# A change to a kernel

A Trainium2 kernel in raw Bass. Each change is traced through the code before it is run; then its result is given, and at the end why.

## The inputs

From the reference program:

~~~python
D_MODEL = 1024
BATCH = 1
SEQ = 1024
DEPTH = 1
DEC_BATCH = 8
DEC_SEQ = 1
PAST_LEN = 8192
PAGE_SIZE = 128
GLA_HEADS = 4
GLA_DK = 64
GLA_DV = 128
GLA_LOWRANK = 16
GLA_TAU = 16.0
GLA_CHUNK = 64
GLA_QK = GLA_HEADS * GLA_DK
GLA_V = GLA_HEADS * GLA_DV
ML_HEADS = 4
ML_D = 128
ML_CHUNK = 64
ML_W = ML_HEADS * ML_D
S5_GROUP = 16
S5_GROUPS = 32
S5_P = 64
S5_WIDTH = S5_GROUP * S5_GROUPS
MEM_LEN = 256
X_HEADS = 4
X_DH = D_MODEL // X_HEADS
D_FF = 2816
CONV_W = 3
EPS = 1e-6
NEG_BIG = -1e30
IN_SPLIT_SIZES = (GLA_QK, GLA_QK, GLA_V, GLA_V, GLA_LOWRANK,
                  ML_W, ML_W, ML_W, ML_W, ML_HEADS, ML_HEADS,
                  S5_WIDTH, D_MODEL, D_MODEL, D_MODEL)
W_IN_COLS = sum(IN_SPLIT_SIZES)
kernel_name = 'hybrid_gla_mlstm_s5_decoder_step'
~~~

The reference program's inputs, by name, type and shape:

~~~text
x_prompt: float32 [1, 1024, 1024]
x_sample: float32 [8, 1, 1024]
mem_prompt: float32 [1, 256, 1024]
cache_mem_k: float32 [1, 8, 256, 4, 256]
cache_mem_v: float32 [1, 8, 256, 4, 256]
state_gla: float32 [1, 8, 4, 64, 128]
state_mlstm_c: float32 [1, 8, 4, 128, 128]
state_mlstm_n: float32 [1, 8, 4, 128]
state_mlstm_m: float32 [1, 8, 4]
state_s5_re: float32 [1, 8, 32, 64]
state_s5_im: float32 [1, 8, 32, 64]
state_ffn_conv: float32 [1, 8, 2, 5632]
norm_mix: float32 [1, 1024]
w_in: float32 [1, 1024, 7192]
w_gla_alpha: float32 [1, 16, 256]
b_gla_alpha: float32 [1, 256]
gla_head_norm: float32 [1, 512]
b_mlstm_i: float32 [1, 4]
b_mlstm_f: float32 [1, 4]
mlstm_head_norm: float32 [1, 512]
s5_lam_re: float32 [1, 32, 64]
s5_lam_im: float32 [1, 32, 64]
s5_log_dt: float32 [1, 32]
s5_b_re: float32 [1, 32, 64, 16]
s5_b_im: float32 [1, 32, 64, 16]
s5_c_re: float32 [1, 32, 16, 64]
s5_c_im: float32 [1, 32, 16, 64]
s5_d: float32 [1, 512]
s5_w_glu: float32 [1, 512, 512]
w_branch_a: float32 [1, 512, 1024]
w_branch_b: float32 [1, 512, 1024]
w_branch_c: float32 [1, 512, 1024]
w_out: float32 [1, 1024, 1024]
norm_cross: float32 [1, 1024]
norm_mem: float32 [1, 1024]
w_cq: float32 [1, 1024, 1024]
w_ck: float32 [1, 1024, 1024]
w_cv: float32 [1, 1024, 1024]
w_co: float32 [1, 1024, 1024]
norm_ffn: float32 [1, 1024]
w_ffn_up: float32 [1, 1024, 5632]
ffn_conv_w: float32 [1, 3, 5632]
ffn_conv_b: float32 [1, 5632]
w_ffn_down: float32 [1, 2816, 1024]
norm_final: float32 [1024]
~~~

## The kernel

This version passes the check below. Parts that the changes do not touch are left out, as marked.

~~~python
import concourse.bass as bass
from concourse import mybir
from contextlib import ExitStack
import math
import numpy as np
F32 = mybir.dt.float32
F32R = mybir.dt.float32r
U8 = mybir.dt.uint8
ACT = mybir.ActivationFunctionType
ALU = mybir.AluOpType
AX = mybir.AxisListType
D = 1024
T = 1024
B = 8
N = T + B
TG, NTG = 344, 3
KT = D // 128
CH, NCH = 128, T // 128
FF = 2816
NF = FF // 128
# ... lines 21 to 35 left out
SL_FFN = SL_OUT + 24
N_SLABS = SL_FFN + 6 * (NF // 2)
# ... lines 38 to 42 left out
G_OUT = G_GATE + 24
G_CQ, G_CO = G_OUT + 8, G_OUT + 16
G_FFN = G_OUT + 24
# ... lines 46 to 49 left out
O_WH = O_WRAW + 8192
O_WL = O_WH + 8192
O_WPL = O_WL + 8192
O_TMP = O_WPL + N * 4
O_RB = O_TMP + 2 * N * 4
# ... lines 55 to 67 left out
FILL_SLAB = list(range(SL_MQ, SL_MQ + 8)) + list(range(SL_GQ, SL_GQ + 8)) + list(range(SL_Z, SL_Z + 24))
# ... lines 69 to 71 left out
class Steps:
# ... lines 73 to 76 left out
        self.i, self.per, self.first = i, per, self.n
# ... lines 78 to 80 left out
    def link(self, ins):
        self.n = self.n + 1
        ins.then_inc(self.sem, 1)
        self.eng.wait_ge(self.sem, self.n if self.i is None else self.i * self.per + self.n)
        return ins
def counts(*steps):
    return lambda name, times: (times - 1) * len(steps) + steps.index(name) + 1
def program(nc, I, O):
    ctx = ExitStack()
    with ctx:
        def sem(name):
            return ctx.enter_context(nc.semaphore(name))
        def at(name, shape, off, dt=F32):
            return nc.alloc_sbuf_tensor_at(name, shape, dt, offset=off)
        ctx.enter_context(nc.sbuf_tensor("fence", [128, (229344 - BASE) // 4], F32))
        ps = ctx.enter_context(nc.psum_tensor("ps", [128, 8, 512], F32))
# ... lines 97 to 99 left out
        WH = at("WH", [128, 2, 8, 128], O_WH, F32R)
        WL = at("WL", [128, 2, 8, 128], O_WL, F32R)
# ... lines 102 to 104 left out
        RB = at("RB", [128, N], O_RB)
        GT = at("GT", [128, N], O_GT)
# ... lines 107 to 113 left out
        CF = cst("CF", [128, 5, 128])
        IDENT, MASKNEG, ONES, PSW = (CF[:, k, :] for k in (0, 2, 3, 4))
        SHIFT = CF[:, 0:2, :].rearrange("p a i -> p (a i)")
        LVL = cst("LVL", [128, LEVELS, 128], U8, 1)
        SC = cst("SC", [128, 64])
        GAIN = SC[:, 0:40].rearrange("p (a b) -> p a b", b=8)
        BALPHA, GLAN, MLN, S5D = SC[:, 40:42], SC[:, 42:46], SC[:, 46:50], SC[:, 50:54]
        SGN, EPSC, BIF, NSGN = SC[:, 54:55], SC[:, 55:56], SC[:, 56:57], SC[:, 57:58]
        WALPHA = cst("WALPHA", [16, 256])
        NRM = cst("NRM", [128, 16])
        def area(name, shape, first, dt=F32):
            assert first + math.prod(shape[1:]) <= ARENA, (name, first + math.prod(shape[1:]), ARENA)
            return at(name, shape, O_ARENA + 4 * first, dt)
        def acc(slot):
            return ps[:, 3 * slot:3 * slot + 3, 0:TG]
        def t3(ap):
            return ap.rearrange("p (a b) -> p a b", b=TG)
# ... lines 131 to 134 left out
        w_hi, w_lo = sem("w_hi"), sem("w_lo")
        wp_loaded = [sem("wp_loaded0"), sem("wp_loaded1")]
        acc_ready, acc_free = sem("acc_ready"), [sem("acc_free0"), sem("acc_free1")]
        sq_ready, norm_dve, norm_pe, norm_act = sem("sq_ready"), sem("norm_dve"), sem("norm_pe"), sem("norm_act")
        norm_tail, norm_rb = sem("norm_tail"), sem("norm_rb")
        xn_ready, xh_ready, xl_ready = sem("xn_ready"), sem("xh_ready"), sem("xl_ready")
        act_step, dve_step = sem("act_step"), sem("dve_step")
        block = ctx.enter_context(nc.Block())
        def evacuated(eng, groups):
            eng.wait_ge(acc_free[0], (groups + 1) // 2)
            eng.wait_ge(acc_free[1], groups // 2)
        def sp_weights(sp):
# ... lines 147 to 150 left out
            first = FILL_SLAB[-1] + 5
# ... lines 152 to 230 left out
        def act_project(act, n0, g0, count, dst, z0, scale=1.0):
            def one(n, g, slot, gslot, z, half):
                act.wait_ge(acc_ready, g + 1)
                nc.scalar.activation(t3(dst[:, bass.ts(z, N)]), acc(gslot), ACT.Copy,
                                     scale=scale).then_inc(acc_free[gslot], 1)
# ... lines 236 to 267 left out
        SS = GT
        def act_square(act, done, count, tile, slot, width):
            if done is not None:
                act.wait_ge(norm_dve, done)
            nc.scalar.activation(TMP[:, slot, 0:width], tile, ACT.Square).then_inc(sq_ready, 1)
        def dve_sum(dve, count, first, slot, width, before):
            dve.wait_ge(sq_ready, count + 1)
            if first:
                nc.vector.tensor_copy(SS[:, 0:width], TMP[:, slot, 0:width]).then_inc(norm_dve, 1)
            else:
                dve.wait_ge(norm_dve, before)
                nc.vector.tensor_tensor(SS[:, 0:width], SS[:, 0:width], TMP[:, slot, 0:width],
                                        ALU.add).then_inc(norm_dve, 1)
# ... lines 281 to 286 left out
        def pe_norm(pe, k, width, groups):
            pe.wait_ge(norm_dve, 9 * k + 8)
            last_col = [] if width == MEM else [(8, N - 128)]
            for c, first in [(c, 128 * c) for c in range(min(width, T) // 128)] + last_col:
                last = pe.matmul(ps[:, 6, c:c + 1], SS[:, first:first + 128], ONES[:, 0:1], start=True, stop=True)
            last.then_inc(norm_pe, 1)
            evacuated(pe, groups)
            pe.wait_ge(norm_dve, 9 * k + 9)
            for t in range(-(-width // TG)):
                c = slice(t * TG, min((t + 1) * TG, width))
                last = pe.matmul(ps[:, t, 0:c.stop - c.start], ONES, SS[:, c], start=True, stop=True)
            last.then_inc(norm_pe, 1)
        def act_norm(act, k, ks, width, hi=None):
            cols = 2 if width == MEM else 9
            act.wait_ge(norm_pe, 2 * k + 1)
            nc.scalar.activation(NRM[:, 0:cols], ps[:, 6, 0:cols], ACT.Sqrt, bias=EPSC,
                                 scale=1.0 / D).then_inc(norm_act, 1)
            act.wait_ge(norm_pe, 2 * k + 2)
            o, p = (t3(RB[:, :]), acc(0)) if width == N else (RB[:, 0:width], ps[:, 0, 0:width])
            nc.scalar.activation(o, p, ACT.Copy).then_inc(norm_act, 1)
            if hi is not None:
                act_round(act, k, hi, width)
# ... lines 309 to 312 left out
        def dve_norm_diag(dve, st, k, width):
            cols = 2 if width == MEM else 9
            dve.wait_ge(norm_act, 2 * k + 1)
            st.link(nc.vector.reciprocal(NRM[:, 0:cols], NRM[:, 0:cols]))
            if width == N:
                st.link(nc.vector.tensor_scalar(SS[:, T:N], IDENT[:, 120:128], NRM[:, 8:9], None, ALU.mult))
            c = min(width, T) // 128
            nc.vector.tensor_tensor(SS[:, 0:c * 128].rearrange("p (c i) -> p c i", i=128),
                                    IDENT.unsqueeze(1).to_broadcast([128, c, 128]),
                                    NRM[:, 0:c].unsqueeze(2).to_broadcast([128, c, 128]), ALU.mult).then_inc(norm_dve, 1)
            dve.wait_ge(norm_act, 2 * k + 2)
# ... lines 324 to 405 left out
        def pe_mem(pe):
# ... lines 407 to 415 left out
            with pe.Fori(0, 3) as i:
                for s in range(2):
                    pe.wait_ge(acc_free[s], i + 1)
# ... lines 419 to 421 left out
            for f in range(2):
                pe.wait_ge(acc_free[f], 4)
                for j in range(4 * f, 4 * f + 4):
                    pe.wait_ge(w_lo, SL_CV + j + 1)
# ... lines 426 to 434 left out
                    last.then_inc(acc_ready if j % 4 == 3 else v_step, 1)
# ... lines 436 to 607 left out
        def pool_s5(pool, st):
# ... lines 609 to 614 left out
            pool.dma_start(O["s5_state"], SOUT[:]).then_inc(s5_stored, 16)
# ... lines 616 to 620 left out
        def act_s5(act):
            for q in range(4):
# ... lines 623 to 648 left out
                nc.scalar.activation(BT2[:, :, 0:64], two(5)[:, :, 64:128], ACT.Copy, scale=-1.0).then_inc(s5_act, 1)
# ... lines 650 to 673 left out
        def dve_s5(dve, st):
# ... lines 675 to 679 left out
            for q in range(4):
# ... lines 681 to 693 left out
                nc.vector.tensor_tensor_scan(flat(EP[:, :, :]), flat(HST[:, :, :]), flat(T4[:, 0]), 0.0,
                                             ALU.mult, ALU.add).then_inc(s5_scan, 1)
# ... lines 696 to 731 left out
        def pe_s5(pe):
            evacuated(pe, G_SU + 4)
            for q in range(4):
# ... lines 735 to 763 left out
                pe.transpose(ps[0:8, 7, 128:256], SUT[:, q, T:N], IDENT).then_inc(s5_pe, 1)
# ... lines 765 to 805 left out
                pe.transpose(ps[:, 7, 0:8], USS2[:, :], IDENT[0:8, 0:8]).then_inc(s5_pe, 1)
        YC = area("YC", [128, 4, N], 8256)
        glu_in, glu_sig, glu_out, yc_stored = sem("glu_in"), sem("glu_sig"), sem("glu_out"), sem("yc_stored")
        def plain_product(pe, n, g, slot, gslot, rhs):
            pe.wait_ge(wp_loaded[slot], n)
            pe.wait_ge(acc_free[gslot], g // 2)
# ... lines 812 to 814 left out
            last.then_inc(acc_ready, 1)
# ... lines 816 to 822 left out
        def act_glu(act):
# ... lines 824 to 826 left out
            for m in range(4):
                act.wait_ge(acc_ready, GR_GLU + m + 1)
                if m >= 2:
                    act.wait_ge(glu_out, m - 1)
                nc.scalar.activation(t3(TMP[:, m % 2, :]), acc((GR_GLU + m) % 2), ACT.Sigmoid).then_inc(glu_sig, 1)
        def dve_glu(dve):
            for m in range(4):
                dve.wait_ge(glu_sig, m + 1)
                dve.sem_inc(acc_free[(GR_GLU + m) % 2], 1)
                nc.vector.tensor_tensor(YC[:, m, :], SUT[:, m, :], TMP[:, m % 2, :], ALU.mult).then_inc(glu_out, 1)
        def pool_glu(pool):
            for m in range(2, 4):
                pool.wait_ge(acc_ready, GR_GLU + m - 1)
# ... lines 840 to 845 left out
        def act_headnorm_square(act, tiles):
            nc.scalar.activation(TMP[:, 0, 0:4 * B].rearrange("p (h b) -> p h b", b=B), tiles[:, :, T:N],
                                 ACT.Square).then_inc(hn_sq, 1)
        def act_headnorm_root(act, k):
            act.wait_ge(hn_sum, k + 1)
            nc.scalar.activation(RB[:, 0:4 * B], ps[:, 6, 0:4 * B], ACT.Sqrt, bias=EPSC, scale=1.0 / 128).then_inc(hn_rms, 1)
        def pe_headnorm(pe, k):
            pe.wait_ge(hn_sq, k + 1)
            pe.matmul(ps[:, 6, 0:4 * B], ONES, TMP[:, 0, 0:4 * B], start=True, stop=True).then_inc(hn_sum, 1)
        def dve_headnorm(dve, st, k, tiles, gain):
            dve.wait_ge(hn_rms, k + 1)
            st.link(nc.vector.reciprocal(RB[:, 0:4 * B], RB[:, 0:4 * B]))
            for h in range(4):
                o_ = tiles[:, h, T:N]
                nc.vector.scalar_tensor_tensor(out=o_, in0=o_, scalar=gain[:, h:h + 1], in1=RB[:, B * h:B * h + B],
                                               op0=ALU.mult, op1=ALU.mult).then_inc(hn_done, 1)
# ... lines 862 to 877 left out
        BCOL = nxt("BCOL", [128, NCH, 4])
# ... lines 879 to 902 left out
        def pool_mlstm(pool):
            for h in range(4):
# ... lines 905 to 909 left out
                pool.dma_start(O["c_s"][h], CS[:, :, :]).then_inc(ml_out, 16)
                pool.wait_ge(ml_dve, ml_did("c", h + 1))
                pool.dma_start(O["c_p"][h], CC[:, NCH, :]).then_inc(ml_out, 16)
# ... lines 913 to 917 left out
            pool.dma_start(O["n_s"], NS[:, :, :]).then_inc(ml_out, 16)
            pool.dma_start(O["m"], MOUT[:, :]).then_inc(ml_out, 16)
        def act_mlstm(act, st):
            act.wait_ge(ml_x, 1)
            st.link(nc.scalar.activation(R[3][:, :], R[3][:, :], ACT.Exp, scale=-1.0))
            nc.scalar.activation(R[3][:, :], R[3][:, :], ACT.Ln, bias=1.0).then_inc(ml_l1, 1)
# ... lines 924 to 927 left out
            nc.scalar.activation(R[4][:, 0:T], R[4][:, 0:T], ACT.Exp, scale=-1.0).then_inc(ml_rows, 1)
# ... lines 929 to 932 left out
            nc.scalar.activation(ROWS[96:100, T:N], R8[2][:, :], ACT.Exp, scale=-1.0).then_inc(ml_rows, 1)
            act_project(act, SL_MV + 2, G_MV + 2, 2, MK, 6)
            for h in range(4):
# ... lines 936 to 943 left out
                for c in range(NCH):
                    nc.scalar.activation(TMP[:, 0, chunk(c)], two(3)[:, c, :], ACT.Exp,
                                         bias=BCOL[:, c, h:h + 1]).then_inc(ml_exp, 1)
# ... lines 947 to 954 left out
                nc.scalar.activation(TMP[:, 0, 0:T].rearrange("p (c i) -> p c i", i=128), KE[:, :, :],
                                     ACT.Square).then_inc(ml_sq, 1)
                act_fill(act, f"m{h}d")
                act.wait_ge(ml_dve, ml_did("ms", h + 1))
                nc.scalar.activation(DEN[:, 2, :], DEN[:, 1, :], ACT.Sqrt, bias=EPSC, scale=1.0 / 128).then_inc(ml_rt, 1)
                act_fill(act, f"m{h}e")
                act.wait_ge(ml_pe, ml_at("ot", h + 1))
                nc.scalar.activation(MQT[:, h, 0:T].rearrange("p (c i) -> p c i", i=128), two(5), ACT.Copy,
                                     scale=MLN[:, h:h + 1]).then_inc(ml_on, 1)
# ... lines 964 to 974 left out
        def dve_mlstm(dve, st):
# ... lines 976 to 1015 left out
            for h in range(4):
# ... lines 1017 to 1029 left out
                for c in range(NCH):
                    if c % 4 == 0:
                        dve.wait_ge(ml_pe, ml_at(("dc0", "dc1")[c // 4], h + 1))
                    ins = nc.vector.scalar_tensor_tensor(out=CC[:, c + 1, :], in0=CC[:, c, :], scalar=EB[:, 3, c:c + 1],
# ... lines 1034 to 1053 left out
                nc.vector.tensor_tensor(VD[:, :, :], ps[0:8, 7, 256:384].unsqueeze(1).to_broadcast([8, 8, 128]),
                                        IDENT[0:8, 0:8].unsqueeze(2).to_broadcast([8, 8, 128]), M).then_inc(ml_dve, 1)
# ... lines 1056 to 1073 left out
        def pe_mlstm(pe):
# ... lines 1075 to 1085 left out
            for h in range(4):
# ... lines 1087 to 1127 left out
                pe.transpose(ps[0:8, 7, 256:384], MVT[:, h, T:N], IDENT).then_inc(ml_pe, 1)
# ... lines 1129 to 1144 left out
                pe.matmul(ps[:, 7, 392:400], ONES, QN[:, :], start=True, stop=True).then_inc(ml_pe, 1)
        def gated(m0_g, sl, base_m, func, tiles):
            def act_part(act, m):
                n, g = sl + m, m0_g + m
                act.wait_ge(acc_ready, g + 1)
                if m >= 2:
                    act.wait_ge(ml_y, base_m + m - 1)
                nc.scalar.activation(t3(TMP[:, m % 2, :]), acc(g % 2), func).then_inc(ml_gate, 1)
                act_hi(act, n + 2, n % 2, 16 * (n // 2 + 2), None)
            def dve_part(dve, m):
                dve.wait_ge(ml_gate, base_m + m + 1)
                dve.sem_inc(acc_free[(m0_g + m) % 2], 1)
                nc.vector.tensor_tensor(tiles[:, m, :], tiles[:, m, :], TMP[:, m % 2, :], ALU.mult).then_inc(ml_y, 1)
# ... lines 1158 to 1192 left out
        def pool_gla(pool):
            pool.wait_ge(ml_out, 160)
            pool.wait_ge(hn_done, 4)
            for hp in range(2):
# ... lines 1197 to 1201 left out
                pool.dma_start(O["gs_s"][hp], GS[:, :, :]).then_inc(gl_out, 16)
                pool.wait_ge(gl_sz, 8 * hp + 8)
                pool.dma_start(O["gs_p"][hp], SZ[:, NCH, :, :]).then_inc(gl_out, 16)
# ... lines 1205 to 1207 left out
        def act_gla_decay(act, st):
            act.wait_ge(ml_dve, ml_did("qn", 4))
            for hp in range(2):
                act.wait_ge(gl_a, hp + 1)
                nc.scalar.activation(t3(AX_[:, hp, :]), acc(hp), ACT.Identity, bias=BALPHA[:, hp:hp + 1]).then_inc(gl_x, 1)
            act_headnorm_square(act, MQT)
            act_headnorm_root(act, 0)
            for hp in range(2):
                act.wait_ge(gl_abs, hp + 1)
                st.link(nc.scalar.activation(LX[:, hp, :], LX[:, hp, :], ACT.Exp, scale=-1.0))
                nc.scalar.activation(LX[:, hp, :], LX[:, hp, :], ACT.Ln, bias=1.0).then_inc(gl_ln, 1)
            for m in range(4):
                mo_act(act, m)
        def act_gla(act, st):
# ... lines 1222 to 1228 left out
            for hp in range(2):
# ... lines 1230 to 1250 left out
                nc.scalar.activation(ATT[:, :, :], four(3), ACT.Square).then_inc(gl_osq, 1)
                act.wait_ge(gl_ms, hp + 1)
                nc.scalar.activation(GMS[:, :], GMS[:, :], ACT.Sqrt, bias=EPSC, scale=1.0 / 128).then_inc(gl_rt, 1)
                act_fill(act, f"g{hp}o")
                act.wait_ge(gl_ot, hp + 1)
                for h2 in range(2):
                    nc.scalar.activation(GVT[:, 2 * hp + h2, 0:T].rearrange("p (c i) -> p c i", i=128),
                                         two(3 + 2 * h2), ACT.Copy, scale=GLAN[:, 2 * hp + h2:2 * hp + h2 + 1]).then_inc(gl_oo, 1)
# ... lines 1259 to 1289 left out
        def dve_gla(dve, st):
# ... lines 1291 to 1311 left out
            for hp in range(2):
# ... lines 1313 to 1324 left out
                for h2 in range(2):
                    if h2 or hp:
                        dve.wait_ge(gl_kv, 2 * hp + h2)
                    nc.vector.tensor_tensor(GVD[:, :, :],
                                            ps[0:8, 7, 128 + 128 * h2:256 + 128 * h2].unsqueeze(1).to_broadcast([8, 8, 128]),
                                            IDENT[0:8, 0:8].unsqueeze(2).to_broadcast([8, 8, 128]), M).then_inc(gl_vd, 1)
# ... lines 1331 to 1341 left out
                for c in range(NCH):
                    for h2 in range(2):
                        pr = slice(64 * h2, 64 * h2 + 64)
                        col = (c % 2) * 256 + 128 * h2
                        ins = nc.vector.scalar_tensor_tensor(out=SZ[pr, c + 1, h2, :], in0=SZ[pr, c, h2, :],
# ... lines 1347 to 1397 left out
        def pe_gla(pe):
            pe.wait_ge(acc_free[1], (G_MO + 4) // 2)
            pe.wait_ge(gl_in, 48)
            for hp in range(2):
# ... lines 1402 to 1412 left out
                if hp == 0:
                    pe.wait_ge(acc_free[0], (G_MO + 5) // 2)
# ... lines 1415 to 1476 left out
        XR = area("XR", [128, KT, N], 0)
# ... lines 1478 to 1497 left out
        def pe_gates(pe):
            for b in range(3):
                pe.wait_ge(yl_ready, 4 * b + 4)
                with pe.Fori(0, 2) as i:
                    for p in range(2):
                        n, g = SL_GATE + 4 * b + p, G_GATE + 8 * b + 2 * p
                        pe.wait_ge(w_lo, i * 2 + (n + 1))
                        for s in range(2):
                            pe.wait_ge(acc_free[(g + s) % 2], i * 2 + (g + s) // 2)
                            split_product(pe, banks((g + s) % 2), n % 2,
                                          lambda k, t: YHS[b][:, k, t * TG:(t + 1) * TG],
                                          lambda k, t: YLS[b][:, k, t * TG:(t + 1) * TG],
                                          4 * s, 4).then_inc(acc_ready, 1)
# ... lines 1511 to 1520 left out
        def act_gates(act):
            act.wait_ge(ml_y, 8)
            act.wait_ge(acc_ready, G_GATE)
            act.dma_start(RAWB[:], I["yb"]).then_inc(yb_in, 16)
            for b in range(3):
                for p in range(4):
# ... lines 1527 to 1536 left out
                    if b == 1 and p in (0, 1):
                        act.wait_ge(acc_ready, G_GATE + 8)
                        if p == 0:
                            act.dma_start(XR[:, 0:4, :], I["xT"][:, 0:4, :]).then_inc(x_again, 16)
                        act_part_hi(act, 2, range(2 * p, 2 * p + 2))
                    act.wait_ge(acc_ready, g + 2)
                    act_hi(act, n + 2, n % 2, 16 * (n // 2 + 2), None)
                    if b == 2:
                        if p == 3:
                            act.wait_ge(x_again, 16)
                            act.dma_start(XR[:, 4:8, :], I["xT"][:, 4:8, :]).then_inc(x_again, 16)
# ... lines 1548 to 1550 left out
        def dve_gates(dve):
            dve.wait_ge(gl_out, 64)
            for b in range(3):
                for p in range(4):
                    n, g = SL_GATE + 4 * b + p, G_GATE + 8 * b + 2 * p
                    for s in range(2):
                        j, slot, tmp, mg = 8 * b + 2 * p + s, (g + s) % 2, TMP[:, s, :], MG[:, 2 * p + s, :]
                        dve.wait_ge(acc_ready, g + s + 1)
                        dve.wait_ge(z_sig, j + 1)
                        nc.vector.tensor_tensor(t3(tmp if b else mg), t3(tmp), acc(slot), ALU.mult).then_inc(acc_free[slot], 1)
                        dve.wait_ge(acc_free[slot], (g + s) // 2 + 1)
                        if b:
                            nc.vector.tensor_tensor(mg, mg, tmp, ALU.add).then_inc(gate_slots, 1)
# ... lines 1564 to 1575 left out
        def act_split(act, ks, src, kts):
            for kt in kts:
                nc.scalar.activation(XH[:, kt, :], src[:, kt, :], ACT.Copy).then_inc(xh_ready, 1)
        def dve_split(dve, ks, src, lo):
            for kt in range(KT):
                dve.wait_ge(xh_ready, KT * ks + kt + 1)
                nc.vector.tensor_tensor(lo[:, kt, :], src[:, kt, :], XH[:, kt, :].bitcast(F32),
                                        ALU.subtract).then_inc(xl_ready, 1)
        def low(name, shape, first, dt=F32):
            assert first + math.prod(shape[1:]) <= 2 * KT * N, name
            return at(name, shape, O_XH + 4 * first, dt)
# ... lines 1587 to 1591 left out
        def next_hi_cols(k, t):
            return next_hi(k)[:, t * TG:(t + 1) * TG]
        def next_lo_cols(k, t):
            return next_lo(k)[:, t * TG:(t + 1) * TG]
        def act_next(act, n0, g0, k, ks, gain):
            for m in range(KT):
                g = g0 + m
                act.wait_ge(acc_free[g % 2], g // 2 + 1)
                nc.scalar.activation(next_hi(m), XR[:, m, :], ACT.Copy,
                                     scale=GAIN[:, gain, m:m + 1]).then_inc(xh_ready, 1)
                act_hi(act, None, (n0 + m) % 2, 16 * ((n0 + m) // 2 + 2), None)
                act_square(act, 9 * k + m - 1, None, XR[:, m, :], m % 2, N)
        def dve_next(dve, st, n0, g0, k, ks, gain, rest=None):
            st.link(nc.vector.memset(SS[:, :], 0.0))
            for m in range(KT):
                g = g0 + m
                dve.wait_ge(acc_ready, g + 1)
                if rest is not None and m == 4:
                    dve.wait_ge(rest, 32)
                x = XR[:, m, :]
                nc.vector.tensor_tensor(t3(x), t3(x), acc(g % 2), ALU.add).then_inc(acc_free[g % 2], 1)
                dve.wait_ge(acc_free[g % 2], g // 2 + 1)
                dve.wait_ge(xh_ready, KT * ks + m + 1)
                nc.vector.scalar_tensor_tensor(out=next_lo(m), in0=x, scalar=GAIN[:, gain, m:m + 1],
                                               in1=next_hi(m).bitcast(F32), op0=ALU.mult,
                                               op1=ALU.subtract).then_inc(xl_ready, 1)
                dve_lo(dve, n0 + m + 2, (n0 + m) % 2)
                dve_sum(dve, KT * k + m, False, m % 2, N, 9 * k + m)
        def pe_entry(pe, n0, g0, k, ks):
            for s in range(2):
                g = g0 + s
                pe.wait_ge(w_lo, n0 + s + 1)
                pe.wait_ge(acc_free[g % 2], g // 2)
                for kt in range(KT):
                    if s == 0:
                        pe.wait_ge(xl_ready, KT * ks + kt + 1)
                    last = split_step(pe, banks(g % 2), (n0 + s) % 2, next_hi_cols, next_lo_cols, kt, kt, KT)
                    if s == 0 and kt == 6:
                        pe.wait_ge(norm_dve, 9 * k + 8)
                        for c in range(NCH):
                            pe.matmul(ps[:, 6, c:c + 1], SS[:, 128 * c:128 * c + 128], ONES[:, 0:1], start=True, stop=True)
                        pe.matmul(ps[:, 6, 8:9], SS[:, N - 128:N], ONES[:, 0:1], start=True,
                                  stop=True).then_inc(norm_pe, 1)
                    if s == 1 and kt == 2:
                        pe.wait_ge(norm_dve, 9 * k + 9)
                        for c in range(2):
                            last = pe.matmul(ps[:, 6 + c, :], ONES, SS[:, 512 * c:512 * c + 512], start=True, stop=True)
                        last.then_inc(norm_pe, 1)
                    if s == 1 and kt == 5:
                        pe.wait_ge(norm_act, 2 * k + 2)
                        pe.matmul(ps[:, 6, 0:B], ONES, SS[:, T:N], start=True, stop=True).then_inc(norm_tail, 1)
                last.then_inc(acc_ready, 1)
        def act_entry(act, k):
            act.wait_ge(norm_pe, 2 * k + 1)
            nc.scalar.activation(NRM[:, 0:9], ps[:, 6, 0:9], ACT.Sqrt, bias=EPSC, scale=1.0 / D).then_inc(norm_act, 1)
            act.wait_ge(norm_pe, 2 * k + 2)
            nc.scalar.activation(RB[:, 0:T].rearrange("p (a b) -> p a b", b=512), ps[:, 6:8, :],
                                 ACT.Copy).then_inc(norm_act, 1)
            act.wait_ge(norm_tail, k - 1)
            nc.scalar.activation(RB[:, T:N], ps[:, 6, 0:B], ACT.Copy).then_inc(norm_rb, 1)
        def pe_out(pe):
            for s in range(2):
                n, g = SL_OUT + s, G_OUT + s
                pe.wait_ge(w_lo, n + 1)
                pe.wait_ge(acc_free[g % 2], g // 2)
# ... lines 1657 to 1660 left out
                last.then_inc(acc_ready, 1)
# ... lines 1662 to 1669 left out
        MK2, MV2 = low("MK2", [128, KT, MEM], 2 * N), low("MV2", [128, 2, D], 2 * N + 2048)
# ... lines 1671 to 1673 left out
        DIA = (low("DIA0", [128, 32, 32], 2 * N + 4424), at("DIA1", [128, 32, 32], O_WPL))
# ... lines 1675 to 1682 left out
        PA = (at("PA0", [128, 4, MEM], O_TMP), at("PA1", [128, 4, MEM], O_RB))
        PT = (at("PT0", [128, 4, 2, 128], O_TMP + N * 4), at("PT1", [128, 4, 2, 128], O_ROWS))
# ... lines 1685 to 1696 left out
        def xlo_cols(k, t):
            return XLO[:, k, t * TG:(t + 1) * TG]
        def pool_cross(pool):
            pool.wait_ge(acc_ready, G_OUT + KT)
            pool.wait_ge(mem_kv_out, 32)
            pool.dma_start(MK2[:], O["mem_k"]).then_inc(mem_again, 16)
            pool.dma_start(MV2[:], O["mem_v"]).then_inc(mem_again, 16)
            pool.wait_ge(acc_ready, G_CQ + KT)
# ... lines 1705 to 1709 left out
        def pe_cross(pe):
# ... lines 1711 to 1720 left out
            def transposes(t):
# ... lines 1722 to 1726 left out
                for h in range(4):
                    for mh in range(2):
                        last = pe.transpose(two(2)[:, 2 * h + mh, :], PA[t % 2][:, h, mh * 128:mh * 128 + 128], IDENT)
# ... lines 1730 to 1753 left out
            def values(h, mh):
                return mh * D + h * 256
            pe.wait_ge(acc_free[0], (G_CQ + KT - 1) // 2)
            pe.wait_ge(acc_free[1], (G_CQ + KT - 2) // 2)
            scores(0, range(0, 3))
            evacuated(pe, G_CQ + KT)
            scores(0, range(3, 4))
            for t in range(8):
# ... lines 1762 to 1781 left out
                if t == MID + 1:
                    pe.wait_ge(y_p, 1)
                    for mh in range(2):
                        last = pe.transpose(ps[:, 2, mh * 128:mh * 128 + 128], S32[:, mh * 128:mh * 128 + 128], IDENT)
# ... lines 1786 to 1794 left out
            for dv in range(2):
                last = pe.transpose(ps[:, 1, dv * 128:dv * 128 + 128], S32[:, dv * 128:dv * 128 + 128], IDENT)
# ... lines 1797 to 1800 left out
        def act_cross(act, st):
            act_entry(act, 2)
            with act.Fori(0, KT // 2) as i:
                for s in range(2):
                    act.wait_ge(acc_ready, i * 2 + (G_CQ + s + 1))
# ... lines 1806 to 1809 left out
            def exps(t):
# ... lines 1811 to 1813 left out
                for h in range(4):
                    nc.scalar.activation(PA[t % 2][:, h, :], score_bank(t, h), ACT.Exp, bias=SMX[:, h, t % 2:t % 2 + 1],
# ... lines 1816 to 1822 left out
            for t in range(7):
# ... lines 1824 to 1832 left out
                if t == MID:
                    act.wait_ge(y_max, 1)
                    nc.scalar.activation(S32[:, :], ps[:, 7, 0:256], ACT.Exp, bias=SM32[:, 0:1],
# ... lines 1836 to 1855 left out
        def dve_cross(dve, st):
            L = st.link
            dve_norm_diag(dve, st, 2, N)
            for k in range(2):
                L(nc.vector.memset(DIA[k][:, :, :], 0.0))
            dve.wait_ge(norm_rb, 1)
            with dve.Fori(0, KT // 2) as i:
                for s in range(2):
                    g = G_CQ + s
                    dve.wait_ge(acc_ready, i * 2 + (g + 1))
                    nc.vector.scalar_tensor_tensor(out=t3(QXF[:, bass.ts(i * 2 + s, N)]), in0=acc(g % 2),
                                                   scalar=256.0 ** -0.5, in1=t3(RB[:, :]), op0=ALU.mult,
                                                   op1=ALU.mult).then_inc(acc_free[g % 2], 1)
                    dve_lo(dve, i * 2 + (SL_CQ + s + 2), (SL_CQ + s) % 2)
            dve.wait_ge(acc_free[(G_CQ + 7) % 2], (G_CQ + 7) // 2 + 1)
            dve.wait_ge(acc_free[(G_CQ + 6) % 2], (G_CQ + 6) // 2 + 1)
# ... lines 1872 to 1874 left out
            for t in range(8):
                if t == MID + 2:
                    dve.wait_ge(y_s, 1)
                    L(nc.vector.tensor_reduce(SM32[:, 2:3], ps[:, 7, 0:256], AX.X, ALU.max))
                    nc.vector.tensor_scalar(SM32[:, 0:1], SM32[:, 2:3], -1.0, None, ALU.mult).then_inc(y_max, 1)
                    dve.wait_ge(y_exp, 1)
                    L(nc.vector.reciprocal(SM32[:, 3:4], SM32[:, 1:2]))
                    nc.vector.tensor_scalar(S32[:, :], S32[:, :], SM32[:, 3:4], None, ALU.mult).then_inc(y_p, 1)
                b0 = first_bank(t)
                dve.wait_ge(x_s, t + 1)
                L(nc.vector.tensor_reduce(SMX[:, :, 4 + t % 2], ps[:, b0:b0 + 2, :].rearrange("p a (h m) -> p (a h) m", m=256),
                                          AX.X, ALU.max))
                nc.vector.tensor_scalar(SMX[:, :, t % 2], SMX[:, :, 4 + t % 2], -1.0, None, ALU.mult).then_inc(x_max, 1)
                dve.wait_ge(x_exp, 4 * t + 4)
                L(nc.vector.reciprocal(SMX[:, :, 6 + t % 2], SMX[:, :, 2 + t % 2]))
                nc.vector.tensor_tensor(PA[t % 2][:, :, :], PA[t % 2][:, :, :],
                                        SMX[:, :, 6 + t % 2:7 + t % 2].to_broadcast([128, 4, MEM]), ALU.mult).then_inc(x_pn, 1)
            dve_split(dve, 4, QX, XLO)
            dve_next(dve, st, SL_CO, G_CO, 3, 5, 3)
        HH = low("HH", [128, 2, 2, N], 2 * N, F32R)
        HL = low("HL", [128, 2, 2, N], 6 * N, F32R)
        UB = low("UB", [128, 2, N + 2], 10 * N)
        CA = low("CA", [128, 2, N], 10 * N + 2072)
        FW = low("FW", [128, 4 * 2 * NF], 10 * N + 2072 + 2 * N)
        FB = low("FB", [128, 2 * NF, 2, B], 10 * N + 2072 + 2 * N + 176)
        UPS = low("UPS", [128, 2 * NF, 10], 10 * N + 2072 + 2 * N + 176 + 704)
# ... lines 1901 to 1913 stand in the diff
            pool.wait_ge(ml_out, 160)
            pool.wait_ge(gl_out, 64)
        def pe_ffn(pe):
            def up(i, n, g, per_n, per_g, first=0):
                for k in range(first, 4):
                    pe.wait_ge(w_lo, i * per_n + (n + k + 1))
                    pe.wait_ge(acc_free[(g + k) % 2], i * (per_g // 2) + (g + k) // 2)
                    split_product(pe, banks((g + k) % 2), (n + k) % 2, next_hi_cols, next_lo_cols, 0, KT).then_inc(acc_ready, 1)
            def down(i, n, g, buf, h_need, per_n, per_g, per_h):
                pe.wait_ge(f_lo, i * per_h + h_need)
                for s in range(2):
                    pe.wait_ge(w_lo, i * per_n + (n + s + 1))
                    for m in range(4):
                        gg = g + 4 * s + m
                        pe.wait_ge(acc_free[gg % 2], i * (per_g // 2) + gg // 2)
                        split_product(pe, banks(gg % 2), (n + s) % 2,
                                      lambda k, t: HH[:, buf, k, t * TG:(t + 1) * TG],
                                      lambda k, t: HL[:, buf, k, t * TG:(t + 1) * TG],
                                      m, 2, 4).then_inc(acc_ready, 1)
            pe_entry(pe, SL_FFN, G_FFN, 3, 5)
            up(0, SL_FFN, G_FFN, 0, 0, 2)
            with pe.Fori(0, (NF // 2 - 1) // 2) as i:
                for c in range(2):
# ... lines 1937 to 1944 stand in the diff
                act.wait_ge(f_conv, i * (per_t // 2) + ((tile + k) // 2 + 1))
                nc.scalar.activation(TMP[:, 0, :], CA[:, 1, :], ACT.Silu).then_inc(f_silu, 1)
            def product_hi(i, tile, k, buf, per_t):
                act.wait_ge(f_mul, i * (per_t // 2) + ((tile + k) // 2 + 1))
                nc.scalar.activation(HH[:, buf, k // 2, :], TMP[:, 1, :], ACT.Copy).then_inc(f_hi, 1)
            def up(i, n, g, tile, buf, per_n, per_g, per_t, whole):
                for k in range(4):
                    act.wait_ge(acc_ready, i * per_g + (g + k + 1))
                    act_hi(act, None, (n + k) % 2, i * (8 * per_n) + 16 * ((n + k) // 2 + 2), None)
                    if k == 1 or k == 3 and whole:
                        silu(i, tile, k, per_t)
                        product_hi(i, tile, k, buf, per_t)
            def down(i, n, g, tile, buf, per_n, per_g, per_t):
                silu(i, tile, 3, per_t)
                act.wait_ge(acc_ready, i * per_g + (g + 4))
                act_hi(act, None, n % 2, i * (8 * per_n) + 16 * (n // 2 + 2), None)
                product_hi(i, tile, 3, buf, per_t)
                act.wait_ge(acc_ready, i * per_g + (g + 8))
                act_hi(act, None, (n + 1) % 2, i * (8 * per_n) + 16 * ((n + 1) // 2 + 2), None)
            up(0, SL_FFN, G_FFN, 0, 0, 0, 0, 0, True)
            with act.Fori(0, (NF // 2 - 1) // 2) as i:
                for c in range(2):
# ... lines 1967 to 1977 stand in the diff
            dve_norm_diag(dve, st, 3, N)
            dve.wait_ge(ffn_in, 32)
            L(nc.vector.memset(UB[:, :, 0:2], 0.0))
            dve.wait_ge(norm_rb, 2)
            dve.sem_inc(u_slots, 2)
            def conv_row(i, c2, k, per_t):
                return i * (per_t // 2) + (c2 + k // 2 + (NF if k % 2 else 0))
            def conv_now(i, c2, k, per_t):
                w = [FW[:, bass.ds(conv_row(i, c2, k, per_t) * 4 + x, 1)] for x in range(4)]
                L(nc.vector.tensor_scalar(CA[:, k % 2, :], UB[:, k % 2, 2:N + 2], w[2], w[3], M, AD))
            def conv_one_back(i, c2, k, per_t):
                w = FW[:, bass.ds(conv_row(i, c2, k, per_t) * 4 + 1, 1)]
                c = CA[:, k % 2, 0:T]
                L(nc.vector.scalar_tensor_tensor(out=c, in0=UB[:, k % 2, 1:T + 1], scalar=w, in1=c, op0=M, op1=AD))
            def conv_two_back(i, c2, k, per_t):
# ... lines 1993 to 1998 left out
                ins = nc.vector.scalar_tensor_tensor(out=c[:, T:N], in0=old[0], scalar=w[0], in1=c[:, T:N], op0=M, op1=AD)
# ... lines 2000 to 2007 left out
            def product_lo(i, tile, k, buf, per_t):
                p = (tile + k) // 2 + 1
                dve.wait_ge(f_hi, i * (per_t // 2) + p)
                nc.vector.tensor_tensor(HL[:, buf, k // 2, :], TMP[:, 1, :], HH[:, buf, k // 2, :].bitcast(F32),
                                        ALU.subtract).then_inc(f_lo, 1)
                dve.wait_ge(f_lo, i * (per_t // 2) + p)
            def up(i, n, g, tile, c2, buf, per_n, per_g, per_t, whole):
                for k in range(4):
                    dve.wait_ge(acc_ready, i * per_g + (g + k + 1))
                    dve.wait_ge(u_slots, i * per_t + (tile + k + 1))
                    nc.vector.tensor_tensor(t3(UB[:, k % 2, 2:N + 2]), acc((g + k) % 2), t3(RB[:, :]),
                                            M).then_inc(acc_free[(g + k) % 2], 1)
                    dve_lo(dve, i * per_n + (n + k + 2), (n + k) % 2)
                    dve.wait_ge(acc_free[(g + k) % 2], i * (per_g // 2) + ((g + k) // 2 + 1))
# ... lines 2022 to 2028 left out
            def down(i, n, g, tile, c2, buf, per_n, per_g, per_t):
                for m in range(8):
                    gg = g + m
                    dve.wait_ge(acc_ready, i * per_g + (gg + 1))
                    x = XR[:, m, :]
                    nc.vector.tensor_tensor(t3(x), t3(x), acc(gg % 2), AD).then_inc(acc_free[gg % 2], 1)
                    if m == 0:
                        conv_now(i, c2, 3, per_t)
                    elif m == 1:
                        conv_one_back(i, c2, 3, per_t)
                    elif m == 2:
                        conv_two_back(i, c2, 3, per_t)
                    elif m == 3:
                        dve_lo(dve, i * per_n + (n + 2), n % 2)
                    elif m == 4:
                        product(i, tile, 3, per_t)
                    elif m == 5:
                        product_lo(i, tile, 3, buf, per_t)
                dve_lo(dve, i * per_n + (n + 3), (n + 1) % 2)
            up(0, SL_FFN, G_FFN, 0, 0, 0, 0, 0, 0, True)
            per = 8 * 4 + 4
            with dve.Fori(0, (NF // 2 - 1) // 2) as i:
                st.enter(i, per)
                for c in range(2):
                    n, g = SL_FFN + 4 + 6 * c, G_FFN + 4 + 12 * c
# ... lines 2054 to 2075 stand in the diff
            sp_final(sp)
        @block.gpsimd
        def _(pool):
            st = Steps(pool, pool_step)
            pool_load_first(pool)
            pool_s5_prepare(pool, st)
            pool_s5_tables(pool, st, 0)
            pool_s5(pool, st)
            pool_glu(pool)
            pool_store_yc(pool)
            pool_mlstm(pool)
            pool_store_yb(pool)
# ... lines 2088 to 2094 stand in the diff
            act_mem(act)
            act_store_mem(act)
            act_mix_in(act)
            act_s5(act)
            act_glu(act)
            act_mlstm(act, st)
            act_gla_decay(act, st)
            act_gla(act, st)
            act_gr(act)
            act_gates(act)
            act_out(act)
            act_cross(act, st)
            act_ffn(act, st)
        @block.vector
        def _(dve):
            st = Steps(dve, dve_step)
# ... lines 2111 to 2143 left out
def lay_out(x):
# ... lines 2145 to 2157 left out
    sizes = (256, 256, 512, 512, 16, 512, 512, 512, 512, 4, 4, 512, D, D, D)
# ... lines 2159 to 2163 left out
    special = z((D, 128), np.float32)
# ... lines 2165 to 2173 left out
    down = f["w_ffn_down"][0].reshape(NF // 2, 2, 128, 2, 4, 128).transpose(0, 3, 2, 1, 4, 5).reshape(NF // 2, 2, 128, 8, 128)
    ffn = [up[[0, NF, 1, NF + 1]]]
    for c in range(1, NF // 2):
        ffn += [up[[2 * c, NF + 2 * c, 2 * c + 1, NF + 2 * c + 1]], down[c - 1]]
    ffn += [down[NF // 2 - 1]]
# ... lines 2179 to 2202 left out
    for k, name in enumerate(("norm_mix", "norm_mem", "norm_cross", "norm_ffn")):
# ... lines 2204 to 2230 left out
    a["cv"] = f["cache_mem_v"][0].reshape(B, 2, 128, D).transpose(0, 2, 1, 3).reshape(B, 128, 2048)
    fw = np.concatenate([f["ffn_conv_w"][0], f["ffn_conv_b"]], 0)
    a["ffn_w"] = fw.reshape(4, 2 * NF, 128).transpose(2, 1, 0).reshape(128, 8 * NF)
    buf = f["state_ffn_conv"][0]
    a["ffn_buf"] = buf.reshape(B, 2, 2 * NF, 128).transpose(3, 2, 1, 0)
    a["buf1"] = buf[:, 1].reshape(128, -1)
    return {k: np.ascontiguousarray(v) for k, v in a.items()}
_OUT = {"y": (128, KT, N), "mem_k": (128, KT, MEM), "mem_v": (128, 2, D), "s5_state": (128, 32, 9),
        "c_s": (4, 128, B, 128), "c_p": (4, 128, 129), "n_s": (128, 4, B), "m": (4, 9),
        "gs_s": (2, 128, B, 128), "gs_p": (2, 128, 2, 128), "up_state": (128, 2 * NF, 10),
        "buf1": (128, B * 2 * FF // 128)}
def tensors(nc, arrays):
    I = {k: nc.dram_tensor(f"in_{k}", v.shape, mybir.dt.from_np(v.dtype), kind="ExternalInput").ap()
         for k, v in arrays.items()}
    O = {k: nc.dram_tensor(f"out_{k}", s, F32, kind="ExternalOutput").ap() for k, s in _OUT.items()}
    for k in ("yb", "yc"):
        I[k] = nc.dram_tensor(f"scratch_{k}", (128, 4, N), F32, kind="Internal").ap()
    I["spill"] = nc.dram_tensor("scratch_spill", (FILLED, 128, N), F32, kind="Internal").ap()
    return I, O
def returned(r):
    y = r["y"].transpose(1, 0, 2).reshape(D, N).T
# ... lines 2252 to 2270 left out
def kernel(**inputs):
# ... lines 2272 to 2275 left out
    I, O = tensors(nc, arrays)
    program(nc, I, O)
    r = run(nc, [{f"in_{k}": v for k, v in arrays.items()}], core_ids=[0]).results[0]
    return returned({k: r[f"out_{k}"] for k in _OUT})
~~~

## The check

Each version is built for the chip and then run in the instruction-level simulator with its race detector on. The run must end, and the outputs must be finite and agree with the reference within bounds. A version can fail by a data race, a semaphore race, a deadlock, NaN or inf, wrong values, a read of memory that it has not written, or a refusal by the build. The simulator fills memory that was never written with NaN and refuses most reads of bytes that still belong to an earlier tile. The race detector takes semaphore waits and drains, with what follows from them, as order. Queue order serves between TensorE's matmuls and transposes, except in the row-tile case below; on another engine it does not order a compute instruction's write after an earlier compute instruction's read, whatever the distance. It also counts as data races, when nothing orders them, two engines on one PSUM bank and 32-partition quadrant, reads included; two matmuls from different row tiles of one tiling mode into one bank and quadrant; and two Pool instructions in which different Q7 cores both read or both write the same 16 partitions, the cores being counted from each operand's start partition. A wait on an engine's compute instruction covers its earlier compute instructions. Most reads of SBUF or PSUM bytes last written under another tensor's name are refused, padding included.

## Change 1, to the kernel above

~~~diff
--- before.py
+++ after.py
@@ -1901,13 +1901,21 @@
         ffn_in, u_slots, f_conv, f_silu, f_mul, f_hi, f_lo = (sem("ffn_in"), sem("u_slots"), sem("f_conv"),
                                                                sem("f_silu"), sem("f_mul"), sem("f_hi"), sem("f_lo"))
         y_ready, y_stored, f_stored = sem("y_ready"), sem("y_stored"), sem("f_stored")
-        def pool_ffn(pool):
+        end_added, G_END = acc_free[0], G_FFN + 124
+        ADDED = (G_END + 1) // 2
+        SQ = at("SQ", [128, 4, TG], O_TMP)
+        def third(t):
+            return slice(t * TG, t * TG + TG)
+        def end_bank(i):
+            return ps[:, i % 6, 0:TG]
+        def pool_ffn(pool, st):
             pool.wait_ge(acc_ready, G_CO + KT)
             pool.dma_start(FW[:], I["ffn_w"]).then_inc(ffn_in, 16)
             pool.dma_start(FB[:], I["ffn_buf"]).then_inc(ffn_in, 16)
             pool.dma_start(O["buf1"], I["buf1"]).then_inc(f_stored, 16)
             pool.wait_ge(u_slots, 2 * NF + 2)
             pool.dma_start(O["up_state"], UPS[:]).then_inc(f_stored, 16)
+            pool_end(pool, st)
             pool.wait_ge(f_stored, 32)
             pool.wait_ge(mem_kv_out, 32)
             pool.wait_ge(s5_stored, 16)
@@ -1937,8 +1945,53 @@
                     n, g = SL_FFN + 4 + 6 * c, G_FFN + 4 + 12 * c
                     up(i, n, g, 12, 24)
                     down(i, n + 4, g + 4, c, 2 * c + 2, 12, 24, 4)
-            down(0, N_SLABS - 2, G_FFN + 124, 0, NF, 0, 0, 0)
-            pe_norm(pe, 4, N, G_FFN + 132)
+            pe.wait_ge(f_lo, NF)
+            pe.wait_ge(w_lo, N_SLABS)
+            for t in range(NTG):
+                for m in range(KT):
+                    i = KT * t + m
+                    if i < 6:
+                        evacuated(pe, G_END)
+                    else:
+                        pe.wait_ge(end_added, ADDED + i - 5)
+                    s = (N_SLABS - 2 + m // 4) % 2
+                    for k in range(2):
+                        w, c = m % 4 + 4 * k, third(t)
+                        pe.matmul(end_bank(i), WH[:, s, w, :], HH[:, 0, k, c], start=(k == 0), stop=False)
+                        pe.matmul(end_bank(i), WH[:, s, w, :], HL[:, 0, k, c], start=False, stop=False)
+                        last = pe.matmul(end_bank(i), WL[:, s, w, :], HH[:, 0, k, c], start=False, stop=(k == 1))
+                    last.then_inc(acc_ready, 1)
+                    if t and m == 3:
+                        pe_end_columns(pe, t - 1)
+                    if t and m == 5:
+                        pe_end_spread(pe, t - 1)
+            pe_end_columns(pe, NTG - 1)
+            pe_end_spread(pe, NTG - 1)
+        def pe_end_columns(pe, t):
+            pe.wait_ge(norm_dve, 36 + KT * t + KT)
+            if t:
+                pe.wait_ge(norm_act, 8 + 2 * t)
+            for j, first in enumerate((0, 128, TG - 128)):
+                last = pe.matmul(ps[:, 6, j:j + 1], SS[:, t * TG + first:t * TG + first + 128], ONES[:, 0:1],
+                                 start=True, stop=True)
+            last.then_inc(norm_pe, 1)
+        def pe_end_spread(pe, t):
+            pe.wait_ge(norm_tail, 2 + t + 1)
+            pe.matmul(ps[:, 7, 0:TG], ONES, SS[:, third(t)], start=True, stop=True).then_inc(norm_pe, 1)
+        def act_end_root(act, t):
+            act.wait_ge(norm_pe, 8 + 2 * t + 1)
+            nc.scalar.activation(NRM[:, 0:3], ps[:, 6, 0:3], ACT.Sqrt, bias=EPSC, scale=1.0 / D).then_inc(norm_act, 1)
+        def act_end_rows(act, t):
+            act.wait_ge(norm_pe, 8 + 2 * t + 2)
+            nc.scalar.activation(RB[:, third(t)], ps[:, 7, 0:TG], ACT.Copy).then_inc(norm_act, 1)
+        def dve_end_diag(dve, st, t):
+            dve.wait_ge(norm_act, 8 + 2 * t + 1)
+            st.link(nc.vector.reciprocal(NRM[:, 0:3], NRM[:, 0:3]))
+            c = t * TG
+            st.link(nc.vector.tensor_scalar(SS[:, c + 256:c + TG], IDENT[:, 384 - TG:128], NRM[:, 2:3], None, ALU.mult))
+            nc.vector.tensor_tensor(SS[:, c:c + 256].rearrange("p (c i) -> p c i", i=128),
+                                    IDENT.unsqueeze(1).to_broadcast([128, 2, 128]),
+                                    NRM[:, 0:2].unsqueeze(2).to_broadcast([128, 2, 128]), ALU.mult).then_inc(norm_tail, 1)
         def act_ffn(act, st):
             act_entry(act, 3)
             def silu(i, tile, k, per_t):
@@ -1967,11 +2020,19 @@
                     n, g = SL_FFN + 4 + 6 * c, G_FFN + 4 + 12 * c
                     up(i, n, g, 4 + 4 * c, (c + 1) % 2, 12, 24, 8, False)
                     down(i, n + 4, g + 4, 4 + 4 * c, (c + 1) % 2, 12, 24, 8)
-            for m in range(KT):
-                g = G_FFN + 124 + m
-                act.wait_ge(acc_free[g % 2], g // 2 + 1)
-                act_square(act, 36 + m - 1, None, XR[:, m, :], m % 2, N)
-            act_norm(act, 4, 6, N)
+            for t in range(NTG):
+                for m in range(KT):
+                    i = KT * t + m
+                    act.wait_ge(end_added, ADDED + i + 1)
+                    if i >= 4:
+                        act.wait_ge(norm_dve, 36 + i - 3)
+                    nc.scalar.activation(SQ[:, i % 4, :], XR[:, m, third(t)], ACT.Square).then_inc(sq_ready, 1)
+                    if t and m == 3:
+                        act_end_root(act, t - 1)
+                    if t and m == 5:
+                        act_end_rows(act, t - 1)
+            act_end_root(act, NTG - 1)
+            act_end_rows(act, NTG - 1)
         def dve_ffn(dve, st):
             L = st.link
             M, AD = ALU.mult, ALU.add
@@ -2054,22 +2115,49 @@
                     up(i, n, g, 4 + 4 * c, 2 + 2 * c, (c + 1) % 2, 12, 24, 8, False)
                     down(i, n + 4, g + 4, 4 + 4 * c, 2 + 2 * c, (c + 1) % 2, 12, 24, 8)
                 st.leave((NF // 2 - 1) // 2)
-            L(nc.vector.memset(SS[:, :], 0.0))
+            dve.wait_ge(norm_rb, 2)
+            def add(i):
+                t, m = divmod(i, KT)
+                dve.wait_ge(acc_ready, G_END + i + 1)
+                x = XR[:, m, third(t)]
+                nc.vector.tensor_tensor(x, x, end_bank(i), AD).then_inc(end_added, 1)
+            def total(i):
+                t, m = divmod(i, KT)
+                dve.wait_ge(sq_ready, KT * 4 + i + 1)
+                if m == 0:
+                    nc.vector.tensor_copy(SS[:, third(t)], SQ[:, i % 4, :]).then_inc(norm_dve, 1)
+                else:
+                    dve.wait_ge(norm_dve, 36 + i)
+                    nc.vector.tensor_tensor(SS[:, third(t)], SS[:, third(t)], SQ[:, i % 4, :], AD).then_inc(norm_dve, 1)
+            for i in range(KT * NTG):
+                add(i)
+                if i:
+                    total(i - 1)
+                if i >= KT and i % KT == 3:
+                    dve_end_diag(dve, st, i // KT - 1)
+            total(KT * NTG - 1)
+            dve_end_diag(dve, st, NTG - 1)
+            dve.wait_ge(norm_act, 8 + 2 * NTG)
             for m in range(KT):
-                g = G_FFN + 124 + m
-                dve.wait_ge(acc_ready, g + 1)
-                x = XR[:, m, :]
-                nc.vector.tensor_tensor(t3(x), t3(x), acc(g % 2), AD).then_inc(acc_free[g % 2], 1)
-                dve_sum(dve, KT * 4 + m, False, m % 2, N, 36 + m)
-            dve_norm_diag(dve, st, 4, N)
-            for kt in range(KT):
-                nc.vector.scalar_tensor_tensor(out=XR[:, kt, :], in0=XR[:, kt, :], scalar=GAIN[:, 4, kt:kt + 1],
-                                               in1=RB[:, :], op0=M, op1=M).then_inc(y_ready, 1)
+                x = XR[:, m, third(NTG - 1)]
+                nc.vector.scalar_tensor_tensor(out=x, in0=x, scalar=GAIN[:, 4, m:m + 1], in1=RB[:, third(NTG - 1)],
+                                               op0=M, op1=M).then_inc(xn_ready, 1)
+        def pool_end(pool, st):
+            for t in range(NTG - 1):
+                pool.wait_ge(norm_act, 8 + 2 * t + 2)
+                for m in range(KT):
+                    x = XR[:, m, third(t)]
+                    st.link(nc.gpsimd.tensor_scalar(x, x, GAIN[:, 4, m:m + 1], None, ALU.mult))
+                    nc.gpsimd.tensor_tensor(x, x, RB[:, third(t)], ALU.mult).then_inc(y_ready, 1)
         def sp_final(sp):
-            for kt in range(KT):
-                sp.wait_ge(y_ready, kt + 1)
-                sp.dma_start(O["y"][:, kt, :], XR[:, kt, :]).then_inc(y_stored, 16)
-            sp.wait_ge(y_stored, 16 * KT)
+            for t in range(NTG):
+                for k in range(2):
+                    if t < NTG - 1:
+                        sp.wait_ge(y_ready, KT * t + 4 * k + 4)
+                    else:
+                        sp.wait_ge(xn_ready, KT * 2 + 4 * k + 4)
+                    sp.dma_start(O["y"][:, 4 * k:4 * k + 4, third(t)], XR[:, 4 * k:4 * k + 4, third(t)]).then_inc(y_stored, 16)
+            sp.wait_ge(y_stored, 16 * 2 * NTG)
         @block.sync
         def _(sp):
             sp_weights(sp)
@@ -2088,7 +2176,7 @@
             pool_gla(pool)
             pool_gates(pool)
             pool_cross(pool)
-            pool_ffn(pool)
+            pool_ffn(pool, st)
         @block.scalar
         def _(act):
             st = Steps(act, act_step)
~~~

### Trace

1. Diff in order.
- New names: `end_added = acc_free[0]`, `G_END`, `ADDED`, `SQ` over O_TMP, `third`, and `end_bank` over PSUM banks 0 to 5. `pool_ffn` takes `st` and calls `pool_end`.
- PE: the last `down` and `pe_norm` become 24 products (3 token thirds by 8 row tiles), with columns in bank 6 and a spread in bank 7.
- ACT: 24 squares into SQ, plus a root and a row copy per third.
- DVE: 24 adds into XR, 24 totals into SS, three diagonals, and scaling of the last third (xn_ready).
- Pool scales thirds 0 and 1 (y_ready). SP issues six stores.

2. Group base. The first `up` makes 4 groups and the loop 5·2·(4+8) = 120, so G_END = G_FFN+124 groups precede the end. `evacuated(pe, G_END)` asks acc_free[0] for (G_END+1)//2, which is ADDED. So add(i) brings acc_free[0] to ADDED+i+1. PE at i=6 waits ADDED+1, meaning add(0), which read bank 0. At i=23 it waits ADDED+18, add(17), bank 5. Bank reuse closes. Can add(0)'s increment meet the `evacuated` wait? add(0) waits `acc_ready` G_END+1, raised by product 0 after that wait; the repeats at i=1..5 ask for a value already observed. Closed.

3. Operands of the products. `down` used `m, 2, 4`; the new index `m % 4 + 4 * k` gives 3, 7 for m=3 and 0, 4 for m=4 in the next slot. The last trip's `down` has n = SL_FFN+62 and makes slabs 64 and 65, so w_lo reaches N_SLABS. HH buffer: at c=1, `(c + 1) % 2` is 0, matching `HH[:, 0, ...]`; `f_lo` ≥ NF is the old need. Each bank gets one start at k=0 and one stop at k=1, 344 columns within 512. The split order matches hi·hi, hi·lo, lo·hi.

4. The removed linked memset was a DVE wait between the last `down` and the next XR reads. Is add(0) now an unordered same-engine read after write? The Trainium skill warns that VectorE program order does not make such a read safe. add(0) waits `acc_ready` G_END+1; product 0 waited for both acc_free counts, which cover all eight XR adds of the last `down`. Closed by the path through PE. The 24 adds touch disjoint XR pieces.

5. SQ bytes: 4·344·4 = 5504, inside TMP's 8256. The squares overwrite TMP slots that silu, product and product_hi used. Square 0 waits ADDED+1; DVE's add(0) follows product_lo, which waited f_hi, so the ACT reads are covered too. SQ slots: at i=4 ACT waits norm_dve 37, total(0); at i=23, 56, total(19). Each total waits `sq_ready` 32+i+1, and SQ is written under that name before it is read. sq_ready stands at 32 after four norms, as the old `KT * 4 + m` used.

6. SS. norm_dve is 36 after norm 3. total(0) copies to 37; total(1) waits 37; total(7) gives 44; total(23) gives 60. Did PE finish reading the old SS diagonal? `dve.wait_ge(norm_rb, 2)` follows ACT's wait on norm_tail 2, PE's last read. Closed. Columns read offsets 0, 128 and 216; the third covers tokens 216 to 343, and the diagonal uses `IDENT[:, 40:128]` for columns 256 to 343, which is partitions 40 to 127 of that chunk. Aligned, 88 columns each.

7. Norm semaphores. Before the end: norm_pe 8, norm_act 8, norm_tail 2. For t=0: columns → norm_pe 9, root → norm_act 9, diagonal → norm_tail 3, spread → norm_pe 10, rows → norm_act 10. The last third ends at norm_pe 14 and norm_act 14, as waited. norm_tail now has DVE increments after PE ones; ACT's wait at 2 precedes norm_rb 2, which DVE waits for, so the two writers are ordered.

8. Reuse of bank 6, bank 7 and NRM. Columns(1) waits norm_act 10, so root 0 and rows 0 have read both banks. Root 1 writes NRM after columns(1), hence after spread 0, hence after norm_tail 3, hence after diagonal 0 read NRM. Inside the diagonal the two earlier writes are linked. The diagonal overwrites SS only after root t, which follows PE's column reads. No two engines share a bank at once: DVE is in 0 to 5, ACT in 6 and 7.

9. Can the four engines lock? DVE issues add(11), total(10), then waits norm_act 9. Root 0 follows square 11, which needs add(11) and total(7), both earlier. Columns(0) follow product 11, which needs add(5). Spread 0 after product 13 needs only diagonal 0; product 13 needs add(7). Rows 0 after square 13 needs add(13), which needs product 13, issued before the spread. Columns(1) after product 19 needs total(15), issued after add(16), and rows 0. At the end columns(2) needs total(23), issued before DVE waits for root 2. The order runs through.

10. Pool. For t=0 it waits norm_act 10: rows 0 wrote that RB third, squares 0 to 7 are earlier ACT instructions that read XR there, and the adds lie behind them. t=1 waits 12 likewise. Each `tensor_scalar` is linked before the `tensor_tensor` that reads x, and all operands are SBUF at partition 0, so the GPSIMD ban on PSUM is not touched. The RB third ACT writes next is disjoint. Pool's Steps state after pool_s5 is in left-out lines.

11. DVE's last third waits norm_act 14, covering squares, rows and its own adds. SP's y_ready thresholds 4, 8, 12, 16 match Pool's 16 increments. xn_ready thresholds 20 and 24 assume 16 earlier increments. The incrementing lines are left out; two eight-tile norms would give 16, consistent with the ks numbering (the gates split is ks 2). y_stored: six stores, 96 = 16·2·3.

12. Forecast. No printed line leaves an access open. The riskiest new access is Pool's in-place write of XR against ACT's square reads, closed by `pool.wait_ge(norm_act, 8 + 2 * t + 2)`. The remaining doubt is the hidden xn_ready base. The version should pass.

Verdict before the run: it passes the check (chance of passing: 80 in 100).

### Result

The version passed the check. It also gave the right result on a Trainium2 chip.

## Why change 1 passed

A near version failed with a semaphore race:

~~~text
SemaphoreRace: DVE (I-5348) increments semaphore 253:y_ready from 7 to 8 and is not ordered after SP (I-448)'s wait for it >= 4, which can be met by Pool (I-1322) (incremented it to 1), Pool (I-1325) (incremented it to 2), Pool (I-1328) (incremented it to 3), Pool (I-1331) (incremented it to 4) and also by Pool (I-1322) (incremented it to 1), Pool (I-1325) (incremented it to 2), Pool (I-1328) (incremented it to 3) and this update: on hardware the wait may pass after either.
~~~

From that version to this one:

~~~diff
--- before.py
+++ after.py
@@ -2142,5 +2142,5 @@
                 x = XR[:, m, third(NTG - 1)]
                 nc.vector.scalar_tensor_tensor(out=x, in0=x, scalar=GAIN[:, 4, m:m + 1], in1=RB[:, third(NTG - 1)],
-                                               op0=M, op1=M).then_inc(y_ready, 1)
+                                               op0=M, op1=M).then_inc(xn_ready, 1)
         def pool_end(pool, st):
             for t in range(NTG - 1):
@@ -2153,5 +2153,8 @@
             for t in range(NTG):
                 for k in range(2):
-                    sp.wait_ge(y_ready, KT * t + 4 * k + 4)
+                    if t < NTG - 1:
+                        sp.wait_ge(y_ready, KT * t + 4 * k + 4)
+                    else:
+                        sp.wait_ge(xn_ready, KT * 2 + 4 * k + 4)
                     sp.dma_start(O["y"][:, 4 * k:4 * k + 4, third(t)], XR[:, 4 * k:4 * k + 4, third(t)]).then_inc(y_stored, 16)
             sp.wait_ge(y_stored, 16 * 2 * NTG)
~~~

The place most easily broken is the store of y, which now has two producers: Pool scales thirds 0 and 1, and DVE scales the last third. SP tells them apart by semaphore. Pool's sixteen increments go to `y_ready`, met by `sp.wait_ge(y_ready, KT * t + 4 * k + 4)` at 4, 8, 12 and 16. DVE's eight go to `xn_ready`, met by `sp.wait_ge(xn_ready, KT * 2 + 4 * k + 4)` at 20 and 24.

In the near version DVE also raised `y_ready`. DVE's last scaling waits `norm_act` 14, which orders it after ACT's rows but not after Pool's scaling or SP's waits. The message shows the result: SP's wait for `>= 4` could be met by four Pool increments, or by three Pool increments and one from DVE. The wait would then pass with the fourth tile of the third not yet scaled, and the store could send it early. The deciding rule, that a wait must not be reachable by an increment ordered neither after it nor after the increments it counts, fits the message.

With separate semaphores each count has one source at this point. The base of 16 on `xn_ready` rests on left-out lines; the passing run is consistent with it. The chip run also gave the right result.

The trace in hindsight. The forecast was right. Step 11 holds the deciding place: it matched `y_ready` 4, 8, 12, 16 to Pool's 16 increments and `xn_ready` 20 and 24 to DVE's, but checked counts only and did not ask whether DVE's increments could meet SP's waits on Pool's. Step 12 named Pool's in-place XR write as riskiest; that was a real hazard, closed by the `norm_act` wait. Step 7 did apply the two-producer question to `norm_tail`. Steps 10 and 11 rested on left-out lines, Pool's Steps state and the `xn_ready` base; the pass is consistent with both.

To carry over. When a change splits one output between two engines and one consumer waits by count, check not only the totals but whether an unordered increment from the second engine could meet a wait meant for the first.
